# Seven-product (Winograd) blocks for part of the second MLP matmul, with a three-part FF split

A Trainium2 kernel in Tile, reviewed for correctness before it was run.

## The reference

~~~python
import math
import jax, jax.numpy as jnp
from jax import lax
import numpy as np
D_MODEL = 2048
BATCH = 1
SEQ = 256
DEPTH = 1
MIX_WIDTH = D_MODEL // 2
N_BRANCHES = 3
EPS = 1e-6
CHUNK = 128
GM_WIDTH = MIX_WIDTH
GM_GROUP_CH = 128
GM_GROUPS = GM_WIDTH // GM_GROUP_CH
S5_WIDTH = MIX_WIDTH
S5_GROUP_CH = 16
S5_GROUPS = S5_WIDTH // S5_GROUP_CH
S5_STATE = 64
DT_MIN = 1e-3
DT_MAX = 1e-1
SB_WIDTH = MIX_WIDTH
SB_HEAD_DIM = 128
SB_HEADS = SB_WIDTH // SB_HEAD_DIM
SB_BLOCK = 128
PROJ_COLS = 2 * GM_WIDTH + S5_WIDTH + 3 * SB_WIDTH + N_BRANCHES * D_MODEL
D_FF = 4 * D_MODEL
kernel_name = "hybrid_gated_gmlp_s5_stickbreak"
def rmsnorm(x, g):
    xf = x.astype(jnp.float32)
    y = xf * lax.rsqrt(jnp.mean(xf * xf, axis=-1, keepdims=True) + EPS)
    return (y * g.astype(jnp.float32)).astype(x.dtype)
def gmlp_mixer(uv, norm_g, w_s, b_s):
    bsz, seq, _ = uv.shape
    z = jax.nn.gelu(uv)
    u, v = jnp.split(z, 2, axis=-1)
    v = rmsnorm(v, norm_g)
    v = v.reshape(bsz, seq // CHUNK, CHUNK, GM_GROUPS, GM_GROUP_CH)
    w = jnp.tril(w_s)
    mixed = jnp.einsum('gts,bcsgh->bctgh', w, v) + jnp.transpose(b_s)[None, None, :, :, None]
    return u * mixed.reshape(bsz, seq, GM_WIDTH)
def s5_mixer(xin, lam_re, lam_im, log_dt, b_re, b_im, c_re, c_im, d, w_glu, b_glu):
    f32 = jnp.float32
    bsz, seq, _ = xin.shape
    u = xin.astype(f32).reshape(bsz, seq, S5_GROUPS, S5_GROUP_CH)
    lam_re = lam_re.astype(f32)
    lam_im = lam_im.astype(f32)
    b_re = b_re.astype(f32)
    b_im = b_im.astype(f32)
    dt = jnp.exp(log_dt.astype(f32))[:, None]
    mag = jnp.exp(lam_re * dt)
    ab_re = mag * jnp.cos(lam_im * dt)
    ab_im = mag * jnp.sin(lam_im * dt)
    den = lam_re * lam_re + lam_im * lam_im
    n_re = ab_re - 1.0
    n_im = ab_im
    k_re = (n_re * lam_re + n_im * lam_im) / den
    k_im = (n_im * lam_re - n_re * lam_im) / den
    bb_re = k_re[..., None] * b_re - k_im[..., None] * b_im
    bb_im = k_re[..., None] * b_im + k_im[..., None] * b_re
    bu_re = jnp.einsum('blgh,gph->blgp', u, bb_re)
    bu_im = jnp.einsum('blgh,gph->blgp', u, bb_im)
    a_re = jnp.broadcast_to(ab_re, bu_re.shape)
    a_im = jnp.broadcast_to(ab_im, bu_im.shape)
    def combine(e_i, e_j):
        ar_i, ai_i, br_i, bi_i = e_i
        ar_j, ai_j, br_j, bi_j = e_j
        return (ar_j * ar_i - ai_j * ai_i,
                ar_j * ai_i + ai_j * ar_i,
                ar_j * br_i - ai_j * bi_i + br_j,
                ar_j * bi_i + ai_j * br_i + bi_j)
    _, _, s_re, s_im = lax.associative_scan(combine, (a_re, a_im, bu_re, bu_im), axis=1)
    y = (jnp.einsum('blgp,ghp->blgh', s_re, c_re.astype(f32))
         - jnp.einsum('blgp,ghp->blgh', s_im, c_im.astype(f32)))
    y = y.reshape(bsz, seq, S5_WIDTH) + d.astype(f32) * xin.astype(f32)
    g = jax.nn.gelu(y)
    out = g * jax.nn.sigmoid(g @ w_glu.astype(f32) + b_glu.astype(f32))
    return out.astype(xin.dtype)
def stick_breaking_attention(q, k, v):
    f32 = jnp.float32
    seq = q.shape[2]
    scale = SB_HEAD_DIM ** -0.5
    outs = []
    for blk in range(seq // SB_BLOCK):
        t0 = blk * SB_BLOCK
        t1 = t0 + SB_BLOCK
        qb = q[:, :, t0:t1].astype(f32)
        kb = k[:, :, :t1].astype(f32)
        vb = v[:, :, :t1].astype(f32)
        z = jnp.einsum('bhtd,bhsd->bhts', qb, kb) * scale
        mask = jnp.arange(t1)[None, :] < jnp.arange(t0, t1)[:, None]
        log_1m = jnp.where(mask, jax.nn.log_sigmoid(-z), 0.0)
        after = lax.cumsum(log_1m, axis=3, reverse=True) - log_1m
        w = jnp.where(mask, jnp.exp(jax.nn.log_sigmoid(z) + after), 0.0)
        outs.append(jnp.einsum('bhts,bhsd->bhtd', w, vb))
    return jnp.concatenate(outs, axis=2).astype(q.dtype)
def setup_inputs(seed: int = 0) -> dict:
    key = jax.random.key(seed)
    ks = jax.random.split(key, 32)
    def nrm(k, shape, scale):
        return jax.random.normal(k, shape, jnp.float32) * scale
    x = nrm(ks[0], (BATCH, SEQ, D_MODEL), 1.0)
    norm1_g = 1.0 + nrm(ks[1], (DEPTH, D_MODEL), 0.05)
    w_in = nrm(ks[2], (DEPTH, D_MODEL, PROJ_COLS), D_MODEL ** -0.5)
    b_gate = nrm(ks[3], (DEPTH, N_BRANCHES, D_MODEL), 0.1)
    gm_norm_g = 1.0 + nrm(ks[4], (DEPTH, GM_WIDTH), 0.05)
    gm_w_s = nrm(ks[5], (DEPTH, GM_GROUPS, CHUNK, CHUNK), CHUNK ** -0.5)
    gm_b_s = 1.0 + nrm(ks[6], (DEPTH, GM_GROUPS, CHUNK), 0.1)
    s5_lambda_re = -0.5 + nrm(ks[7], (DEPTH, S5_GROUPS, S5_STATE), 0.01)
    s5_lambda_im = (math.pi * jnp.arange(S5_STATE, dtype=jnp.float32))[None, None, :] \
        + nrm(ks[8], (DEPTH, S5_GROUPS, S5_STATE), 0.01)
    s5_log_dt = jax.random.uniform(ks[9], (DEPTH, S5_GROUPS), jnp.float32,
                                   math.log(DT_MIN), math.log(DT_MAX))
    s5_b_re = nrm(ks[10], (DEPTH, S5_GROUPS, S5_STATE, S5_GROUP_CH), (2 * S5_GROUP_CH) ** -0.5)
    s5_b_im = nrm(ks[11], (DEPTH, S5_GROUPS, S5_STATE, S5_GROUP_CH), (2 * S5_GROUP_CH) ** -0.5)
    s5_c_re = nrm(ks[12], (DEPTH, S5_GROUPS, S5_GROUP_CH, S5_STATE), (2 * S5_STATE) ** -0.5)
    s5_c_im = nrm(ks[13], (DEPTH, S5_GROUPS, S5_GROUP_CH, S5_STATE), (2 * S5_STATE) ** -0.5)
    s5_d = nrm(ks[14], (DEPTH, S5_WIDTH), 1.0)
    s5_w_glu = nrm(ks[15], (DEPTH, S5_WIDTH, S5_WIDTH), S5_WIDTH ** -0.5)
    s5_b_glu = nrm(ks[16], (DEPTH, S5_WIDTH), 0.02)
    w_branch = nrm(ks[17], (DEPTH, N_BRANCHES, MIX_WIDTH, D_MODEL), MIX_WIDTH ** -0.5)
    w_out = nrm(ks[18], (DEPTH, D_MODEL, D_MODEL), D_MODEL ** -0.5)
    norm2_g = 1.0 + nrm(ks[19], (DEPTH, D_MODEL), 0.05)
    w_mlp_in = nrm(ks[20], (DEPTH, D_MODEL, D_FF), D_MODEL ** -0.5)
    w_mlp_out = nrm(ks[21], (DEPTH, D_FF, D_MODEL), D_FF ** -0.5)
    final_g = 1.0 + nrm(ks[22], (D_MODEL,), 0.05)
    return {"x": x, "norm1_g": norm1_g, "w_in": w_in, "b_gate": b_gate,
            "gm_norm_g": gm_norm_g, "gm_w_s": gm_w_s, "gm_b_s": gm_b_s,
            "s5_lambda_re": s5_lambda_re, "s5_lambda_im": s5_lambda_im, "s5_log_dt": s5_log_dt,
            "s5_b_re": s5_b_re, "s5_b_im": s5_b_im, "s5_c_re": s5_c_re, "s5_c_im": s5_c_im,
            "s5_d": s5_d, "s5_w_glu": s5_w_glu, "s5_b_glu": s5_b_glu,
            "w_branch": w_branch, "w_out": w_out, "norm2_g": norm2_g,
            "w_mlp_in": w_mlp_in, "w_mlp_out": w_mlp_out, "final_g": final_g}
def reference(x, norm1_g, w_in, b_gate, gm_norm_g, gm_w_s, gm_b_s,
              s5_lambda_re, s5_lambda_im, s5_log_dt, s5_b_re, s5_b_im, s5_c_re, s5_c_im,
              s5_d, s5_w_glu, s5_b_glu, w_branch, w_out, norm2_g,
              w_mlp_in, w_mlp_out, final_g):
    bsz, seq, _ = x.shape
    o_a = 2 * GM_WIDTH
    o_b = o_a + S5_WIDTH
    o_c = o_b + 3 * SB_WIDTH
    for l in range(DEPTH):
        h = rmsnorm(x, norm1_g[l])
        proj = h @ w_in[l]
        uv = proj[..., :o_a]
        s5_in = proj[..., o_a:o_b]
        qkv = proj[..., o_b:o_c].reshape(bsz, seq, 3, SB_HEADS, SB_HEAD_DIM)
        qkv = jnp.transpose(qkv, (2, 0, 3, 1, 4))
        gates = jax.nn.sigmoid(proj[..., o_c:].reshape(bsz, seq, N_BRANCHES, D_MODEL) + b_gate[l])
        y_a = gmlp_mixer(uv, gm_norm_g[l], gm_w_s[l], gm_b_s[l])
        y_b = s5_mixer(s5_in, s5_lambda_re[l], s5_lambda_im[l], s5_log_dt[l],
                       s5_b_re[l], s5_b_im[l], s5_c_re[l], s5_c_im[l],
                       s5_d[l], s5_w_glu[l], s5_b_glu[l])
        y_c = stick_breaking_attention(qkv[0], qkv[1], qkv[2])
        y_c = jnp.transpose(y_c, (0, 2, 1, 3)).reshape(bsz, seq, SB_WIDTH)
        ys = jnp.stack([y_a, y_b, y_c], axis=2)
        br = jnp.einsum('blnw,nwd->blnd', ys, w_branch[l])
        merged = jnp.sum(gates * br, axis=2)
        x = x + merged @ w_out[l]
        h2 = rmsnorm(x, norm2_g[l])
        x = x + jnp.square(jax.nn.relu(h2 @ w_mlp_in[l])) @ w_mlp_out[l]
    return rmsnorm(x, final_g)
_drawn_inputs = setup_inputs
def setup_inputs(seed=0):
    import zlib
    import numpy as np
    out = dict(_drawn_inputs(seed))
    spreads = {}
    factors = {'gm_norm_g': 5.006,
     's5_lambda_re': 64.0,
     's5_lambda_im': 45.24,
     's5_log_dt': 45.616,
     's5_b_re': 63.56,
     's5_b_im': 63.864,
     's5_c_re': 63.32,
     's5_c_im': 63.056,
     's5_b_glu': 51.375}
    for name, (base, spread) in spreads.items():
        noise = np.random.default_rng([zlib.crc32(name.encode()), seed]).standard_normal(out[name].shape)
        drawn = base * np.exp(spread * noise) if base else spread * noise
        out[name] = __import__('jax').numpy.asarray(drawn.astype(out[name].dtype))
    for name, factor in factors.items():
        out[name] = (out[name] * factor).astype(out[name].dtype)
    return out
~~~

## The kernel before

This version passed the check below.

Parts that the change does not touch are left out, as marked.

~~~python
import math
from contextlib import ExitStack
import numpy as np
import concourse.bass as bass
import concourse.tile as tile
from concourse import mybir
from concourse._compat import with_exitstack
F32 = mybir.dt.float32
F32R = mybir.dt.float32r
I32 = mybir.dt.int32
AF = mybir.ActivationFunctionType
ALU = mybir.AluOpType
AX = mybir.AxisListType
P = 128
D = 2048
T = 256
NT = T // P
KT = D // P
MIX = 1024
MT = MIX // P
FF = 8192
NPAIR = 32
EPS = 1e-6
NACT = 34
NWARM = 12
WIDE = ("u", "q", "k")
NRAW = 4
MANUAL = [getattr(mybir.EngineType, n) for n in ("PE", "DVE", "Activation", "SP")]
UNIT_NS = 2560.0
NCRED = 2
MAGIC = 12582912.0
C_G1, C_G2, C_GM, C_D, C_GLU = 0, 16, 32, 40, 48
NCOLS = 56
class Split:
    def __init__(self, ctx, nkt, name):
        self.ctx, self.name = ctx, name
        self.t = [None] * (nkt // 2)
    def pair(self, i):
        if self.t[i] is None:
            self.t[i] = self.ctx.a4([P, 2, 2, T], F32R, f"{self.name}{i}")
        return self.t[i]
    def hi(self, kt):
        return self.pair(kt // 2)[:, kt % 2, 0, :]
    def lo(self, kt):
        return self.pair(kt // 2)[:, kt % 2, 1, :]
    def both(self, kt):
        return self.pair(kt // 2)[:, kt % 2].rearrange("p h t -> p (h t)")
class Ctx:
    pass
class Metered:
    def __init__(self, eng):
        self.eng, self.spent = eng, 0.0
    def __getattr__(self, name):
        fn = getattr(self.eng, name)
        def call(*a, **kw):
            o = kw.get("out", a[0] if a else None)
            n = 1
            for d in o.shape[1:]:
                n *= d
            if name == "tensor_reduce":
                n = 16
            fast = name in ("tensor_scalar", "memset", "tensor_copy")
            self.spent += (180 if n <= 128 else 65) + n * (0.52 if fast else 1.042)
            return fn(*a, **kw)
        return call
@with_exitstack
def hybrid_trunk(
    ctx: ExitStack,
    tc: tile.TileContext,
    x: bass.AP,
    xT: bass.AP,
    w_in: bass.AP,
    w_wide: bass.AP,
    w_br: bass.AP,
    w_out: bass.AP,
    w_glu: bass.AP,
    w_m1: bass.AP,
    w_m2: bass.AP,
    cols: bass.AP,
    b_gate: bass.AP,
    final_g: bass.AP,
    gm_ws: bass.AP,
    gm_bs: bass.AP,
    s5_par: bass.AP,
    s5_b: bass.AP,
    s5_c: bass.AP,
    out: bass.AP,
):
    nc = tc.nc
    V, S, G, PE = Metered(nc.vector), nc.scalar, nc.gpsimd, nc.tensor
    ctx.enter_context(tc.manual_schedule(engines=set(MANUAL)))
    const = ctx.enter_context(tc.tile_pool(name="const", bufs=1))
    acts = ctx.enter_context(tc.tile_pool(name="acts", bufs=NACT))
    wraw = ctx.enter_context(tc.tile_pool(name="wraw", bufs=NRAW))
    whi = ctx.enter_context(tc.tile_pool(name="whi", bufs=4))
    wlo = ctx.enter_context(tc.tile_pool(name="wlo", bufs=4))
    s5w = ctx.enter_context(tc.tile_pool(name="s5w", bufs=2))
    ps_mm = ctx.enter_context(tc.tile_pool(name="ps_mm", bufs=2, space=bass.MemoryType.PSUM))
    ps_sd = ctx.enter_context(tc.tile_pool(name="ps_sd", bufs=4, space=bass.MemoryType.PSUM))
    env = Ctx()
    def a4(shape, dt, name):
        return acts.tile(shape, dt, tag="a4", name=name)
    env.a4 = a4
    def cst(shape, name, dt=F32):
        return const.tile(shape, dt, tag=name, name=name)
    def t2k(shape, name):
        return s5w.tile(shape, F32, tag="t2k", name=name)
    def side(name):
        return ps_sd.tile([P, 512], F32, tag="sd", name=name)
    units = []
    def add_units(src, g, k0, k1):
        r = []
        for ku in range(k0, k1):
            r.append(len(units))
            units.append(src[g, ku])
        return r
    plan = []
    for kind, i, g in (("s5", 0, 4), ("s5", 1, 5), ("q", 0, 6), ("k", 0, 8), ("v", 0, 10),
                       ("q", 1, 7), ("k", 1, 9), ("v", 1, 11),
                       ("vg", 0, 2), ("vg", 1, 3), ("u", 0, 0), ("u", 1, 1)):
        if kind in WIDE:
            g = 2 * (2 * WIDE.index(kind) + i)
            plan.append((kind, i, [add_units(w_wide, g + j, 0, 4) for j in range(2)]))
        else:
            plan.append((kind, i, add_units(w_in, g, 0, 8)))
    for d in range(4):
        for n in (2, 0):
            plan.append((f"gate{n}", d, add_units(w_in, 12 + 4 * n + d, 0, 8)))
            plan.append((f"br{n}", d, add_units(w_br[n], d, 0, 4)))
    for d in range(4):
        plan.append(("gate1", d, add_units(w_in, 12 + 4 + d, 0, 8)))
    for i in range(2):
        plan.append(("glu", i, add_units(w_glu, i, 0, 4)))
    for d in range(4):
        plan.append(("br1", d, add_units(w_br[1], d, 0, 4)))
    for i in range(4):
        plan.append(("out", i, add_units(w_out, i, 0, 8)))
    for q in range(4):
        for i in range(0, 8, 2):
            if (q, i) == (0, 0):
                ab = [add_units(w_m1, 0, 0, 3), add_units(w_m1, 1, 0, 3)]
                for j in range(2):
                    ab[j] += add_units(w_m1, j, 3, 4)
                plan.append(("m1", (q, i), ab))
            else:
                plan.append(("m1", (q, i), [add_units(w_m1, 8 * q + i + j, 0, 4) for j in range(2)]))
        for i in range(4):
            plan.append(("m2", (q, i), add_units(w_m2, i, 8 * q, 8 * q + 8)))
    raws, loaded = [], {}
    def dma_to(n, parts=1):
        while len(raws) <= min(n, len(units) - 1):
            u = len(raws)
            raw = wraw.tile([P, 2, 512], F32, tag="raw", name=f"raw{u}")
            w = 2 // parts
            for k in range(0, 2, w):
                nc.sync.dma_start(raw[:, k:k + w, :], units[u][:, k:k + w, :])
            raws.append(raw)
    nconv = [0]
    def conv_to(n, parts=1):
        while nconv[0] <= min(n, len(units) - 1):
            u = nconv[0]
            dma_to(u)
            raw = raws[u]
            raws[u] = None
            if u >= len(units) - 4:
                hi, lo = (a4([P, 2, 512], F32R, f"{n_}{u}") for n_ in ("hi", "lo"))
            else:
                hi = whi.tile([P, 2, 512], F32R, tag="hi", name=f"hi{u}")
                lo = wlo.tile([P, 2, 512], F32R, tag="lo", name=f"lo{u}")
            w = 2 // parts
            for j in range(parts):
                k = slice(j * w, j * w + w)
                S.copy(hi[:, k, :], raw[:, k, :])
                V.tensor_sub(lo[:, k, :], raw[:, k, :], hi[:, k, :].bitcast(F32))
            loaded[u] = (hi, lo)
            nconv[0] += 1
    BAR = "bar"
    tasks = []
    credit = [0.0]
    def pump():
        credit[0] = min(credit[0] + UNIT_NS - V.spent, NCRED * UNIT_NS)
        V.spent = 0.0
        for ent in list(tasks):
            while credit[0] > V.spent:
                try:
                    c = next(ent[1])
                except StopIteration:
                    tasks.remove(ent)
                    break
                if c == BAR:
                    break
    def drain(name):
        for ent in list(tasks):
            if ent[0] == name:
                for _ in ent[1]:
                    pass
                tasks.remove(ent)
    def spawn(name, gen, front=True):
        tasks.insert(0 if front else len(tasks), (name, gen))
    slot = [0]
    late = []
    def flush():
        due = [f for n, f in late if n <= slot[0]]
        late[:] = [e for e in late if e[0] > slot[0]]
        for f in due:
            f()
    def later(n, f):
        late.append((slot[0] + n, f))
    def begin_unit(u, lead):
        dma_to(u + 5)
        conv_to(u + lead)
        flush()
        return loaded.pop(u)
    def end_unit():
        pump()
        slot[0] += 1
    def two_banks(name):
        return ps_mm.tile([P, 2, 512], F32, tag="mm", name=name)
    def run_W(groups, src):
        steps = [(g, i) for g, (us, _) in enumerate(groups) for i in range(len(us) - 1)]
        steps += [(g, len(us) - 1) for g, (us, _) in enumerate(groups)]
        pts = {}
        for g, i in steps:
            us, evac = groups[g]
            if g not in pts:
                pts[g] = two_banks(f"mm{us[0]}")
            pt = pts[g]
            last = 4 * len(us) - 1
            hi, lo = (w.rearrange("p a (b c) -> p (a b) c", b=2) for w in begin_unit(us[i], 3))
            for nb in range(2):
                for k in range(4):
                    PE.matmul(pt[:, nb, :], lhsT=hi[:, k, nb * P:(nb + 1) * P], rhs=src.both(4 * i + k),
                              start=4 * i + k == 0, stop=False)
            for nb in range(2):
                for k in range(4):
                    PE.matmul(pt[:, nb, T:], lhsT=lo[:, k, nb * P:(nb + 1) * P], rhs=src.hi(4 * i + k),
                              start=False, stop=4 * i + k == last)
            if i == len(us) - 1:
                later(1, lambda pt=pt, evac=evac: evac(pt))
            end_unit()
    def wide_sum(ps, name):
        t = t2k([P, 2, T], name)
        S.copy(t, ps[:, :, T:])
        V.tensor_add(t, ps[:, :, :T], t)
        return t
    def run_T(us, src, evac, lead=3, mid=None, delay=1):
        pt = two_banks(f"mm{us[0]}")
        ps = [pt[:, b, :].rearrange("p (e t) -> p e t", e=2) for b in range(2)]
        nk = len(us)
        for i, u in enumerate(us):
            hi, lo = begin_unit(u, lead)
            order = [(nb, k) for nb in range(4) for k in range(2)]
            if u == 0:
                order.sort(key=lambda e: e[1])
            for n, (nb, k) in enumerate(order):
                po = ps[nb // 2][:, nb % 2, :]
                kt = 2 * i + k
                wh = hi[:, k, nb * P:(nb + 1) * P]
                PE.matmul(po, lhsT=wh, rhs=src.hi(kt), start=kt == 0 and nb % 2 == 0, stop=False)
                PE.matmul(po, lhsT=wh, rhs=src.lo(kt), start=False, stop=False)
                if n == 3 and mid is not None:
                    mid(i)
            for nb in range(4):
                po = ps[nb // 2][:, nb % 2, :]
                for k in range(2):
                    kt = 2 * i + k
                    PE.matmul(po, lhsT=lo[:, k, nb * P:(nb + 1) * P], rhs=src.hi(kt), start=False,
                              stop=kt == 2 * nk - 1 and nb % 2 == 1)
            if i == nk - 1:
                for b in range(2):
                    late.append((slot[0] + delay, lambda b=b: evac(b, ps[b])))
                flush()
            end_unit()
    def run_N(us, src, evac):
        pt = two_banks(f"mm{us[0]}")
        ps = [pt[:, tt, :] for tt in range(NT)]
        nk = len(us)
        for i, u in enumerate(us):
            hi, lo = begin_unit(u, 3)
            for part in range(2):
                for tt in range(NT):
                    for k in range(2):
                        kt = 2 * i + k
                        assert src.t[kt // 2] is not None
                        xh = src.hi(kt)[:, tt * P:(tt + 1) * P]
                        xl = src.lo(kt)[:, tt * P:(tt + 1) * P]
                        if part == 0:
                            PE.matmul(ps[tt], lhsT=xh, rhs=hi[:, k, :], start=kt == 0, stop=False)
                            PE.matmul(ps[tt], lhsT=xl, rhs=hi[:, k, :], start=False, stop=False)
                        else:
                            PE.matmul(ps[tt], lhsT=xh, rhs=lo[:, k, :], start=False,
                                      stop=kt == 2 * nk - 1)
            if i == nk - 1:
                for tt in range(NT):
                    late.append((slot[0] + 1, lambda tt=tt: evac(tt, ps[tt])))
            end_unit()
    def run_last(us, src, evac):
        w = []
        nk = len(us)
        for tt, c0, c1 in ((0, 0, 512), (1, 0, 256), (1, 256, 512)):
            po = side(f"mml{tt}_{c0}")[:, 0:c1 - c0]
            for kt in range(2 * nk):
                if kt % 2 == 0 and tt == 0:
                    w.append(begin_unit(us[kt // 2], 7))
                    slot[0] += 1
                hi, lo = (t[:, kt % 2, c0:c1] for t in w[kt // 2])
                xh = src.hi(kt)[:, tt * P:(tt + 1) * P]
                xl = src.lo(kt)[:, tt * P:(tt + 1) * P]
                PE.matmul(po, lhsT=xh, rhs=hi, start=kt == 0, stop=False)
                PE.matmul(po, lhsT=xh, rhs=lo, start=False, stop=False)
                PE.matmul(po, lhsT=xl, rhs=hi, start=False, stop=kt == 2 * nk - 1)
            evac(tt, c0, c1, po)
    def inv_rms(ss, n, name):
        w = ss.shape[1]
        s = cst([P, w], name + "_s")
        V.tensor_reduce(out=s, in_=ss, axis=AX.X, op=ALU.add)
        V.tensor_scalar(out=s, in0=s, scalar1=1.0 / n, scalar2=EPS, op0=ALU.mult, op1=ALU.add)
        r = cst([P, w], name + "_r")
        G.tensor_tensor(r, s, mhalf[:, 0:w], ALU.pow)
        return r
    def sumsq(src, acc, junk):
        S.activation(junk, src, AF.Square, accum_out=acc)
    def split1(dst, kt, src):
        S.copy(dst.hi(kt), src)
        V.tensor_sub(dst.lo(kt), src, dst.hi(kt).bitcast(F32))
    def split2(dst, i, src):
        t = dst.pair(i)
        S.copy(t[:, :, 0, :], src)
        V.tensor_sub(t[:, :, 1, :], src, t[:, :, 0, :].bitcast(F32))
    def transposes(chunk, half, name):
        pts = []
        for j in range(2):
            pt = side(f"{name}_{j}")
            for tt in range(NT):
                PE.transpose(pt[:, tt * P:(tt + 1) * P],
                             chunk[:, tt, (2 * half + j) * P:(2 * half + j + 1) * P], ident)
            pts.append(pt)
        return pts
    def split_scaled(pts, dst, kt0, gcol):
        for j, pt in enumerate(pts):
            kt = kt0 + j
            sc = colv[:, gcol + kt:gcol + kt + 1]
            S.activation(dst.hi(kt), pt[:, :T], AF.Copy, scale=sc)
            V.scalar_tensor_tensor(out=dst.lo(kt), in0=pt[:, :T], scalar=sc,
                                   in1=dst.hi(kt).bitcast(F32), op0=ALU.mult, op1=ALU.subtract)
    xt = [a4([P, NT, 512], F32, f"x{c}") for c in range(4)]
    xf = [a4([P, 4, T], F32, f"xf{c}") for c in range(4)]
    def load_xT(c, lo=0, hi=4):
        nc.sync.dma_start(xf[c][:, lo:hi, :], xT[c, :, lo:hi, :])
    def load_x(c):
        S.dma_start(xt[c], x[:, c * 512:(c + 1) * 512].rearrange("(a p) c -> p a c", p=P))
# ... lines 352 to 359 left out
    load_xT(3)
    mhalf = cst([P, NT], "mhalf")
    V.memset(mhalf, -0.5)
    S.copy(cst([P, NT], "warm"), mhalf)
    colv = cst([P, NCOLS], "colv")
    S.dma_start(colv, cols)
# ... lines 366 to 372 left out
    nones = cst([P, P], "nones", F32R)
    V.tensor_scalar(out=nones, in0=ones, scalar1=-1.0, scalar2=None, op0=ALU.mult)
    ntri = cst([P, P], "ntri", F32R)
    tri = t2k([P, P], "tri")
    G.affine_select(out=tri, in_=ones, pattern=[[-1, P]], compare_op=ALU.is_gt,
                    fill=0.0, base=0, channel_multiplier=1)
    V.tensor_scalar(out=ntri, in0=tri, scalar1=-1.0, scalar2=None, op0=ALU.mult)
    pw = side("pwarm")
    def warm(n):
# ... lines 382 to 423 left out
    def dve_exp(dst, src, name):
        sh = list(src.shape)
        def tmp(n, dt=F32):
            return s5w.tile(sh, dt, tag="e" + n, name=f"{name}_{n}", bufs=1)
# ... lines 428 to 448 left out
    def s5_prep():
# ... lines 450 to 493 left out
        t1 = s5w.tile([P, 2, NPAIR, 8], F32, tag="T1", name="et1", bufs=1)
        t2 = s5w.tile([P, 2, NPAIR, 8], F32, tag="T2", name="et2", bufs=1)
# ... lines 496 to 521 left out
    def s5_run():
        mag, kre, kim, e1, e16, e128 = (st[n] for n in ("mag", "kre", "kim", "e1", "e16", "e128"))
        bu_of, cks, cts, tab, py, pbs, tmp = {}, {}, {}, {}, {}, {}, {}
        def load_c(h):
            cts[h] = s5w.tile([P, 2, 4, 32], F32, tag="ct", name=f"ct{h}", bufs=1)
# ... lines 527 to 542 left out
        def make_ck(h):
            ct = cts.pop(h)
            ck = s5w.tile([P, 2, 4, 32], F32, tag="ck", name=f"ck{h}")
            u1 = s5w.tile([P, 2, 4, 32], F32, tag="T1", name=f"cu1_{h}", bufs=1)
            u2 = s5w.tile([P, 2, 4, 32], F32, tag="T2", name=f"cu2_{h}", bufs=1)
# ... lines 548 to 556 left out
        def table_a(ch):
            j0 = 2 * ch
            cs = tab[ch] = a4([P, 2, 2, T], F32, f"cs{ch}")
            t1 = s5w.tile([P, 2, 2, P], F32, tag="T1", name=f"tt1_{ch}", bufs=1)
            t2 = s5w.tile([P, 2, 2, P], F32, tag="T2", name=f"tt2_{ch}", bufs=1)
# ... lines 562 to 591 left out
        def rotate(cs, z, sign):
            t1 = s5w.tile([P, 2, 2, T], F32, tag="T1", name="rt1", bufs=1)
            t2 = s5w.tile([P, 2, 2, T], F32, tag="T2", name="rt2", bufs=1)
# ... lines 595 to 675 left out
    yc = Split(env, MT, "yc")
    def attention(half):
        scale = 1.0 / math.sqrt(P)
        fl = "p e b t -> p (e b t)"
        for hb in (2 * half, 2 * half + 1):
# ... lines 681 to 703 left out
            V.scalar_tensor_tensor(out=sf, in0=zf, scalar=0.0, in1=lf, op0=ALU.max, op1=ALU.add)
            sh, sl = (a4([P, 2, 3, P], F32R, f"sp{n}{hb}") for n in "hl")
            S.copy(sh, sp)
            V.scalar_tensor_tensor(out=zf, in0=zf, scalar=0.0, in1=lf, op0=ALU.min, op1=ALU.subtract)
            V.tensor_sub(sl, sp, sh.bitcast(F32))
            yield 2600
            yield BAR
            yield BAR
            pcs = []
            for e, h in enumerate(hs):
                pc = side(f"pc{h}")
                for n, s in enumerate((sh, sl)):
                    PE.matmul(pc[:, 0:T + P], lhsT=ntri, rhs=s[:, e].rearrange("p b t -> p (b t)"),
                              start=n == 0, stop=False)
                    PE.matmul(pc[:, P:T], lhsT=nones, rhs=s[:, e, 2, :], start=False, stop=n == 1)
                pcs.append(pc)
            yield BAR
            for e in range(2):
# ... lines 722 to 727 left out
            pys = []
            for e, h in enumerate(hs):
                p = side(f"pyc{h}")
                c0 = (h % 4) * P
                PE.matmul(p[:, 0:T], lhsT=v[:, 0, c0:c0 + P],
                          rhs=le[:, e, 0:2, :].rearrange("p b t -> p (b t)"), start=True, stop=False)
                PE.matmul(p[:, P:T], lhsT=v[:, 1, c0:c0 + P], rhs=le[:, e, 2, :], start=False, stop=True)
                pys.append(p)
            yield BAR
            for e, h in enumerate(hs):
                split1(yc, h, pys[e][:, 0:T])
            yield 700
    uT, vg = [None, None], [None, None]
    ya = Split(env, MT, "ya")
    gm = {}
    def gmlp_load():
        ws = a4([P, MT, P], F32, "ws")
        S.dma_start(ws, gm_ws)
        bs = a4([P, MT, P], F32, "bs")
        S.dma_start(bs, gm_bs.partition_broadcast(P))
        gm.update(ws=ws, bs=bs)
    def gmlp():
        ws, bs = gm["ws"], gm["bs"]
# ... lines 751 to 755 left out
        for g in range(2):
            for tt in range(NT):
                V.tensor_scalar(out=vg[g][:, tt, :], in0=vg[g][:, tt, :], scalar1=rv[:, tt:tt + 1],
                                scalar2=None, op0=ALU.mult)
            yield 700
        yield BAR
        while "u" not in gm:
            yield BAR
        for i in range(MT // 2):
            pm = side(f"pm{i}")
            pv = pm.rearrange("p (g c t) -> p g c t", g=2, c=NT)
            for e in range(2):
                g = 2 * i + e
                c0 = (g % 4) * P
                for c in range(NT):
                    PE.matmul(pv[:, e, c, :], lhsT=vg[g // 4][:, c, c0:c0 + P], rhs=ws[:, g, :],
                              start=True, stop=True)
            yield BAR
            m = t2k([P, 2, T], f"gmix{i}")
            for e in range(2):
                g = 2 * i + e
                V.scalar_tensor_tensor(out=m[:, e, :].rearrange("p (c t) -> p c t", c=NT), in0=pv[:, e],
                                       scalar=colv[:, C_GM + g:C_GM + g + 1],
                                       in1=bs[:, g:g + 1, :].to_broadcast([P, NT, P]),
                                       op0=ALU.mult, op1=ALU.add)
            g = 2 * i
            V.tensor_mul(m, m, uT[g // 4][:, g % 4:g % 4 + 2, :])
            yield 1300
            split2(ya, i, m)
            yield 600
    merged, gate, x2, st2, ffs, fg = {}, {}, [], {}, {}, []
    yb = Split(env, MT, "yb")
    ms = Split(env, KT, "ms")
    xs2 = Split(env, KT, "xz")
    def finish(tt):
        w = cst([P, 1], f"r3_{tt}")
        V.tensor_reduce(out=w, in_=ss3[:, tt:tt + 1, :], axis=AX.X, op=ALU.add)
        r = cst([P, 1], f"r3r_{tt}")
        G.tensor_tensor(r, w, mhalf[:, 0:1], ALU.pow)
        for c in range(4):
            v = (x2[c] if c < 3 else fg[4])[:, tt, :]
            V.tensor_scalar(out=v, in0=v, scalar1=r, scalar2=math.sqrt(D), op0=ALU.mult, op1=ALU.mult)
            nc.sync.dma_start(out[tt * P:(tt + 1) * P, c * 512:(c + 1) * 512], v)
    b2t = [P, 2, T]
    rb = rbc[:, None, :].to_broadcast(b2t)
    def do_proj(kind, i, us):
        dsts = {"s5": s5x, "q": qT, "k": kT, "u": uT}[kind]
        def ev(b, ps):
            if dsts[i] is None:
                dsts[i] = a4([P, 4, T], F32, f"{kind}{i}")
            dst = dsts[i]
            o = dst[:, 2 * b:2 * b + 2, :]
            V.tensor_mul(o, ps if kind == "s5" else wide_sum(ps, f"w{kind}{i}_{b}"), rb)
            if kind == "u":
                def act():
                    S.activation(o, o, AF.Gelu_apprx_tanh)
                    if i == 1 and b == 1:
                        gm["u"] = True
                later(1, act)
            if kind == "s5" and b == 1 and i == 1:
                spawn("s5", s5_go(), front=False)
        if kind == "s5":
            run_T(us, xs, ev)
        else:
            for j, u in enumerate(us):
                run_W([(u, lambda ps, j=j: ev(j, ps))], xs)
    def s5_go():
        while any(n == "s5p" for n, _ in tasks):
            yield BAR
        yield from s5_run()
    def do_nat(kind, i, us):
        dsts = vN if kind == "v" else vg
        def ev(tt, ps):
            if tt == 0:
                dsts[i] = a4([P, NT, 512], F32, f"{kind}{i}")
            dst = dsts[i]
            S.activation(dst[:, tt, :], ps, AF.Gelu_apprx_tanh if kind == "vg" else AF.Copy,
                         scale=r1[0][:, tt:tt + 1])
            if kind == "vg":
                sumsq(dst[:, tt, :], ssv[:, tt, i:i + 1], ps)
            if kind == "v" and tt == 1:
                spawn(f"att{i}", attention(i))
            if kind == "vg" and i == 1 and tt == 1:
                spawn("gmlp", gmlp())
        if kind == "vg" and i == 1:
            gmlp_load()
        run_N(us, xs, ev)
    def do_gate(n, d, us):
        gb = []
        def bias():
            gb.append(s5w.tile([P, 512], F32, tag="gb", name=f"gb{n}_{d}", bufs=1))
            S.dma_start(gb[0], b_gate[n, d * 512:(d + 1) * 512].partition_broadcast(P))
        later(3, bias)
        def ev(tt, ps):
            if tt == 0:
                gate[n, d] = a4([P, NT, 512], F32, f"gate{n}_{d}")
            gt = gate[n, d][:, tt, :]
            V.scalar_tensor_tensor(out=gt, in0=ps, scalar=r1[0][:, tt:tt + 1], in1=gb[0],
                                   op0=ALU.mult, op1=ALU.add)
            later(1 + tt, lambda: S.activation(gt, gt, AF.Sigmoid))
        run_N(us, xs, ev)
    def merged_T(d):
        for half in range(2):
            yield BAR
            pts = transposes(merged[d], half, f"mt{d}_{half}")
            yield BAR
            for j, pt in enumerate(pts):
                split1(ms, 4 * d + 2 * half + j, pt[:, :T])
            yield 900
    def do_branch(n, d, us):
        if n != 1:
            drain({2: "att1", 0: "gmlp"}[n])
        def ev(tt, ps):
            if n == 2:
                merged[d] = gate[n, d]
            g = gate[n, d][:, tt, :]
            m = merged[d][:, tt, :]
            V.tensor_mul(g, g, ps)
            if n != 2:
                V.tensor_add(m, m, g)
            if n == 1 and tt == 1:
                spawn(f"mt{d}", merged_T(d))
        run_N(us, {2: yc, 0: ya, 1: yb}[n], ev)
    def do_glu(i, us):
        if i == 0:
            drain("s5")
        def ev(b, ps):
            t = t2k([P, 2, T], f"glu{i}_{b}")
            for e in range(2):
                c = C_GLU + 4 * i + 2 * b + e
                S.activation(t[:, e, :], ps[:, e, :], AF.Sigmoid, bias=colv[:, c:c + 1])
            V.tensor_mul(t, t, s5x[i][:, 2 * b:2 * b + 2, :])
            split2(yb, 2 * i + b, t)
        run_T(us, gs, ev, delay=0)
    def do_out(c, us):
        t = a4([P, NT, 512], F32, f"x2_{c}")
        S.dma_start(t, x[:, c * 512:(c + 1) * 512].rearrange("(a p) c -> p a c", p=P))
        x2.append(t)
        def ev(tt, ps):
            V.tensor_add(t[:, tt, :], t[:, tt, :], ps)
            sumsq(t[:, tt, :], ss2[:, tt, c:c + 1], ps)
            if tt == 1:
                spawn(f"tr{c}", tr())
                if c == 3:
                    spawn("r2", rr(), front=False)
        def tr():
            for half in range(2):
                yield BAR
                pts = transposes(t, half, f"zt{c}_{half}")
                yield BAR
                split_scaled(pts, xs2, 4 * c + 2 * half, C_G2)
                yield 800
        def rr():
            r2 = inv_rms(ss2, D, "r2")
            rsq = st2["rsq"] = cst([P, NT], "rsq")
            yield BAR
            V.tensor_mul(rsq, r2, r2)
        run_N(us, ms, ev)
    def do_m1(q, i0, uss):
        if i0 == 0:
            ffs[q] = Split(env, 16, f"ff{q}_")
        def ev(ps, i):
            t = wide_sum(ps, f"relu{q}_{i}")
            def square():
                V.scalar_tensor_tensor(out=t, in0=t, scalar=0.0, in1=t, op0=ALU.max, op1=ALU.mult)
                split2(ffs[q], i, t)
            later(1, square)
        groups = [(us, lambda ps, i=i0 + j: ev(ps, i)) for j, us in enumerate(uss)]
        if (q, i0) == (0, 0):
            run_W(groups, xs2)
        else:
            for g in groups:
                run_W([g], xs2)
    def do_m2(q, c, us):
        if q == 3 and c == 0:
            for j in range(2):
                f = a4([P, 2, 512], F32, f"fg{j}")
                S.dma_start(f, final_g[j * 1024:(j + 1) * 1024].rearrange("(a c) -> a c", a=2)
                            .partition_broadcast(P))
                fg.extend((f[:, 0, :], f[:, 1, :]))
            fg.append(a4([P, NT, 512], F32, "last"))
        def ev_at(tt, c0, c1, ps):
            v = x2[c][:, tt, c0:c1]
            V.scalar_tensor_tensor(out=v, in0=ps, scalar=st2["rsq"][:, tt:tt + 1], in1=v,
                                   op0=ALU.mult, op1=ALU.add)
            if q == 3:
                part = c + (c0 > 0)
                sumsq(v, ss3[:, tt, part:part + 1], ps)
                V.tensor_mul(v if c < 3 else fg[4][:, tt, c0:c1], v, fg[c][:, c0:c1])
                if c == 3 and c1 == 512:
                    finish(tt)
        if (q, c) == (3, 3):
            run_last(us, ffs[q], ev_at)
        else:
            run_N(us, ffs[q], lambda tt, ps: ev_at(tt, 0, 512, ps))
    for kind, arg, us in plan:
        if kind == "s5" and arg == 0:
            x_half(0)
            conv_to(0, parts=2)
            def ev0(b, ps):
                V.tensor_mul(s5x[0][:, 2 * b:2 * b + 2, :], ps, rb)
            def mid0(i):
                if i == 0:
                    x_half(1)
                elif i in (1, 3, 5):
                    x_half(i + 1)
                    conv_to(i + 1)
                    x_half(i + 2)
                conv_to(max(i + 1, {4: 6, 5: 7, 6: 8, 7: 10}.get(i, 0)))
                if i in (2, 3, 4, 5):
                    load_x(i - 2)
                if i == 6:
                    spawn("rows", norm1_sums())
                if i == 7:
                    s5_load_b()
                    spawn("s5p", s5_prep(), front=False)
            run_T(us, xs, ev0, lead=0, mid=mid0, delay=8)
        elif kind in ("s5", "q", "k", "u"):
            do_proj(kind, arg, us)
        elif kind in ("v", "vg"):
            do_nat(kind, arg, us)
        elif kind.startswith("gate"):
            do_gate(int(kind[4]), arg, us)
        elif kind.startswith("br"):
            do_branch(int(kind[2]), arg, us)
        elif kind == "glu":
            do_glu(arg, us)
        elif kind == "out":
            do_out(arg, us)
        elif kind == "m1":
            do_m1(*arg, us)
        else:
            do_m2(*arg, us)
def _tiles(w):
    k, n = w.shape
    return np.ascontiguousarray(w.reshape(k // 256, 2, P, n // 512, 512).transpose(3, 0, 2, 1, 4))
def _tiles_T(w):
    k, n = w.shape
    t = np.ascontiguousarray(w.reshape(k // 512, 4, P, n // 256, 256).transpose(3, 0, 2, 1, 4))
    return t.reshape(n // 256, k // 512, P, 2, 512)
def _cols(v):
    return v.reshape(-1, P).T
def _layout(x, norm1_g, w_in, b_gate, gm_norm_g, gm_w_s, gm_b_s, s5_lambda_re, s5_lambda_im, s5_log_dt,
            s5_b_re, s5_b_im, s5_c_re, s5_c_im, s5_d, s5_w_glu, s5_b_glu, w_branch, w_out, norm2_g,
            w_mlp_in, w_mlp_out, final_g):
    a = {}
    a["x"] = x.reshape(T, D)
    a["xT"] = x.reshape(T, 4, 4, P).transpose(1, 3, 2, 0)
    a["w_in"] = _tiles(w_in[0])
    a["w_wide"] = _tiles_T(np.concatenate([w_in[0][:, c:c + MIX] for c in (0, 3 * MIX, 4 * MIX)], axis=1))
    a["w_br"] = np.stack([_tiles(w_branch[0, n]) for n in range(3)])
    a["w_out"] = _tiles(w_out[0])
    a["w_glu"] = _tiles(s5_w_glu[0])
    a["w_m1"] = _tiles_T(w_mlp_in[0])
    a["w_m2"] = _tiles(w_mlp_out[0])
    a["cols"] = np.concatenate([_cols(norm1_g[0]), _cols(norm2_g[0]), _cols(gm_norm_g[0]),
                                _cols(s5_d[0]), _cols(s5_b_glu[0])], axis=1)
    a["b_gate"] = b_gate[0]
    a["final_g"] = final_g
    a["gm_ws"] = gm_w_s[0].transpose(2, 0, 1)
    a["gm_bs"] = gm_b_s[0]
    def states(v):
        return v.reshape(NPAIR, P).T
    par = np.empty((P, 3, NPAIR), np.float32)
    par[:, 0] = states(s5_lambda_re[0])
    par[:, 1] = states(s5_lambda_im[0])
    par[:, 2] = states(np.broadcast_to(s5_log_dt[0][:, None], (64, 64)))
    a["s5_par"] = par
    b = np.zeros((4, 2, 16, 8, 2, 2, 64), np.float32)
    c = np.zeros((2, 64, 8, 2, 4, 2, 16), np.float32)
    for ri, (bb, cc) in enumerate(((s5_b_re, s5_c_re), (s5_b_im, s5_c_im))):
        bb = bb[0].reshape(8, 4, 2, 64, 16)
        cc = cc[0].reshape(8, 4, 2, 16, 64)
        for r in range(2):
            b[:, r, :, :, ri, r, :] = bb[:, :, r].transpose(1, 3, 0, 2)
            c[r, :, :, ri, :, r, :] = cc[:, :, r].transpose(3, 0, 1, 2)
    a["s5_b"] = b.reshape(P, 8, 2 * P)
    a["s5_c"] = c.reshape(P, 8, 2, 4, 32)
    return {n: np.ascontiguousarray(v) for n, v in a.items()}
def kernel(**inputs):
    import concourse.bacc as _bacc
    from concourse.bass_utils import run_bass_kernel_spmd as _run
    nc = _bacc.Bacc("TRN2", target_bir_lowering=False, num_devices=1)
    arrays = {f"in_{n}": v for n, v in _layout(**{n: np.asarray(v) for n, v in inputs.items()}).items()}
    args = {n[3:]: nc.dram_tensor(n, v.shape, mybir.dt.from_np(v.dtype), kind="ExternalInput").ap()
            for n, v in arrays.items()}
    args["out"] = nc.dram_tensor("out_0", (T, D), F32, kind="ExternalOutput").ap()
    with tile.TileContext(nc) as tc:
        hybrid_trunk(tc, **args)
    r = _run(nc, [arrays], core_ids=[0])
    return r.results[0]["out_0"].reshape(1, T, D)
~~~

## The change

The change cuts tensor-engine work in the second MLP matmul. Every fourth 256-row K unit is computed for two token halves and two 512-column blocks with Winograd's seven products instead of eight. Weight combinations are formed while units are converted, from a new host layout `w_seven`. Activation combinations are formed once per such unit, after the squared ReLU, and kept as split hi/lo tiles. The FF dimension is regrouped into parts of 12, 12 and 8 units, and the shared products are merged on VectorE before the residual add.

~~~diff
--- before.py
+++ after.py
@@ -28,8 +28,12 @@
 MANUAL = [getattr(mybir.EngineType, n) for n in ("PE", "DVE", "Activation", "SP")]
 UNIT_NS = 2560.0
 NCRED = 2
 MAGIC = 12582912.0
+PARTS = (12, 12, 8)
+FIRST = [sum(PARTS[:q]) for q in range(len(PARTS) + 1)]
+LAST = len(PARTS) - 1
+EVERY = 4
 C_G1, C_G2, C_GM, C_D, C_GLU = 0, 16, 32, 40, 48
 NCOLS = 56
 class Split:
     def __init__(self, ctx, nkt, name):
@@ -75,8 +79,9 @@
     w_out: bass.AP,
     w_glu: bass.AP,
     w_m1: bass.AP,
     w_m2: bass.AP,
+    w_seven: bass.AP,
     cols: bass.AP,
     b_gate: bass.AP,
     final_g: bass.AP,
     gm_ws: bass.AP,
@@ -106,9 +111,9 @@
     def t2k(shape, name):
         return s5w.tile(shape, F32, tag="t2k", name=name)
     def side(name):
         return ps_sd.tile([P, 512], F32, tag="sd", name=name)
-    units = []
+    units, seven = [], {}
     def add_units(src, g, k0, k1):
         r = []
         for ku in range(k0, k1):
             r.append(len(units))
@@ -134,23 +139,41 @@
     for d in range(4):
         plan.append(("br1", d, add_units(w_br[1], d, 0, 4)))
     for i in range(4):
         plan.append(("out", i, add_units(w_out, i, 0, 8)))
-    for q in range(4):
-        for i in range(0, 8, 2):
+    for q, nk in enumerate(PARTS):
+        for i in range(0, nk, 2):
+            g = FIRST[q] + i
             if (q, i) == (0, 0):
                 ab = [add_units(w_m1, 0, 0, 3), add_units(w_m1, 1, 0, 3)]
                 for j in range(2):
                     ab[j] += add_units(w_m1, j, 3, 4)
                 plan.append(("m1", (q, i), ab))
             else:
-                plan.append(("m1", (q, i), [add_units(w_m1, 8 * q + i + j, 0, 4) for j in range(2)]))
-        for i in range(4):
-            plan.append(("m2", (q, i), add_units(w_m2, i, 8 * q, 8 * q + 8)))
+                plan.append(("m1", (q, i), [add_units(w_m1, g + j, 0, 4) for j in range(2)]))
+        for h in range(2):
+            if (q, h) == (LAST, 1):
+                for c in (2, 3):
+                    plan.append(("m2", (q, c), add_units(w_m2, c, FIRST[q], FIRST[q + 1])))
+                continue
+            us = []
+            for k in range(nk):
+                ku = FIRST[q] + k
+                if k % EVERY == 0:
+                    n = len(units)
+                    units.extend((w_seven[h, ku // EVERY, 0], w_seven[h, ku // EVERY, 1], None))
+                    seven.update({n: "a", n + 1: "c", n + 2: "e"})
+                    us.append((n, n + 1, n + 2))
+                else:
+                    us.append([add_units(w_m2, 2 * h + c, ku, ku + 1)[0] for c in range(2)])
+            plan.append(("m2s", (q, h), us))
     raws, loaded = [], {}
     def dma_to(n, parts=1):
         while len(raws) <= min(n, len(units) - 1):
             u = len(raws)
+            if units[u] is None:
+                raws.append(None)
+                continue
             raw = wraw.tile([P, 2, 512], F32, tag="raw", name=f"raw{u}")
             w = 2 // parts
             for k in range(0, 2, w):
                 nc.sync.dma_start(raw[:, k:k + w, :], units[u][:, k:k + w, :])
@@ -161,8 +184,12 @@
             u = nconv[0]
             dma_to(u)
             raw = raws[u]
             raws[u] = None
+            if u in seven:
+                conv_seven(u, raw)
+                nconv[0] += 1
+                continue
             if u >= len(units) - 4:
                 hi, lo = (a4([P, 2, 512], F32R, f"{n_}{u}") for n_ in ("hi", "lo"))
             else:
                 hi = whi.tile([P, 2, 512], F32R, tag="hi", name=f"hi{u}")
@@ -173,8 +200,32 @@
                 S.copy(hi[:, k, :], raw[:, k, :])
                 V.tensor_sub(lo[:, k, :], raw[:, k, :], hi[:, k, :].bitcast(F32))
             loaded[u] = (hi, lo)
             nconv[0] += 1
+    part = {}
+    def split_unit(u, raw):
+        hi = whi.tile([P, 2, 512], F32R, tag="hi", name=f"hi{u}")
+        lo = wlo.tile([P, 2, 512], F32R, tag="lo", name=f"lo{u}")
+        S.copy(hi, raw)
+        V.tensor_sub(lo, raw, hi.bitcast(F32))
+        return hi, lo
+    def conv_seven(u, raw):
+        if seven[u] == "a":
+            part["a"] = raw
+            loaded[u] = split_unit(u, raw)
+        elif seven[u] == "c":
+            d = part["d"] = s5w.tile([P, 2, 512], F32, tag="T1", name=f"d{u}", bufs=1)
+            part["x"] = raw
+            V.tensor_sub(d, part["a"], raw[:, 0:1, :].to_broadcast([P, 2, 512]))
+            loaded[u] = split_unit(u, d)
+        else:
+            a, d, x = (part.pop(n) for n in "adx")
+            b = s5w.tile([P, 2, 512], F32R, tag="T2", name=f"b{u}", bufs=1)
+            S.copy(b[:, 0, :], x[:, 1, :])
+            V.tensor_sub(b[:, 1, :], x[:, 1, :], b[:, 0, :].bitcast(F32))
+            V.tensor_add(x[:, 0, :], d[:, 1, :], a[:, 0, :])
+            V.tensor_sub(x[:, 1, :], x[:, 1, :], x[:, 0, :])
+            loaded[u] = (*split_unit(u, x), b)
     BAR = "bar"
     tasks = []
     credit = [0.0]
     def pump():
@@ -293,8 +344,74 @@
             if i == nk - 1:
                 for tt in range(NT):
                     late.append((slot[0] + 1, lambda tt=tt: evac(tt, ps[tt])))
             end_unit()
+    def run_seven(us, src, forms, evac):
+        top, bot = two_banks(f"top{us[0][0]}"), two_banks(f"bot{us[0][0]}")
+        bank = {(t, c): p[:, c, :] for t, p in enumerate((top, bot)) for c in range(2)}
+        for n in (1, 5, 7, 6):
+            bank[n] = side(f"p{n}_{us[0][0]}")
+        triples = sum(len(u) == 3 for u in us)
+        left = {b: 6 * (len(us) - triples) for b in bank if b not in (1, 5, 6, 7)}
+        for b in (1, 5, 6, 7, (0, 0), (0, 1), (1, 0)):
+            left[b] = left.get(b, 0) + 3 * triples
+        begun = set()
+        def mm(b, x, w):
+            left[b] -= 1
+            PE.matmul(bank[b], lhsT=x, rhs=w, start=b not in begun, stop=left[b] == 0)
+            begun.add(b)
+        def half(kt, t):
+            return tuple(x[:, t * P:(t + 1) * P] for x in (src.hi(kt), src.lo(kt)))
+        def form(k, f):
+            return tuple(forms[k][:, f, e, :] for e in range(2))
+        def product(b, x, w):
+            mm(b, x[0], w[0])
+            mm(b, x[1], w[0])
+            mm(b, x[0], w[1])
+        def std(u, k, c, t, w):
+            for part in range(2):
+                for e in range(2):
+                    xh, xl = half(2 * k + e, t)
+                    if part == 0:
+                        mm((t, c), xh, w[0][:, e, :])
+                        mm((t, c), xl, w[0][:, e, :])
+                    else:
+                        mm((t, c), xh, w[1][:, e, :])
+        shared = max(k for k, u in enumerate(us) if len(u) == 3)
+        for k, u in enumerate(us):
+            if len(u) == 3:
+                a = begin_unit(u[0], 3)
+                product(1, half(2 * k, 0), [w[:, 0, :] for w in a])
+                end_unit()
+                d = begin_unit(u[1], 3)
+                product(5, form(k, 0), [w[:, 0, :] for w in d])
+                product(7, form(k, 2), [w[:, 1, :] for w in d])
+                product((0, 1), form(k, 3), [w[:, 1, :] for w in a])
+                end_unit()
+                hi, lo, b = begin_unit(u[2], 3)
+                product((0, 0), half(2 * k + 1, 0), (b[:, 0, :], b[:, 1, :]))
+                product(6, form(k, 1), (hi[:, 0, :], lo[:, 0, :]))
+                product((1, 0), half(2 * k + 1, 1), (hi[:, 1, :], lo[:, 1, :]))
+                if k == shared:
+                    later(1, lambda: evac[0](bank))
+                end_unit()
+            elif k < len(us) - 1:
+                for c in range(2):
+                    w = begin_unit(u[c], 3)
+                    for t in range(NT):
+                        std(u[c], k, c, t, w)
+                    end_unit()
+            else:
+                w0 = begin_unit(u[0], 3)
+                std(u[0], k, 0, 0, w0)
+                end_unit()
+                w1 = begin_unit(u[1], 2)
+                std(u[1], k, 1, 0, w1)
+                std(u[0], k, 0, 1, w0)
+                std(u[1], k, 1, 1, w1)
+                later(1, lambda: evac[1](top, bot))
+                end_unit()
+        assert not any(left.values())
     def run_last(us, src, evac):
         w = []
         nk = len(us)
         for tt, c0, c1 in ((0, 0, 512), (1, 0, 256), (1, 256, 512)):
@@ -782,9 +899,9 @@
             V.tensor_mul(m, m, uT[g // 4][:, g % 4:g % 4 + 2, :])
             yield 1300
             split2(ya, i, m)
             yield 600
-    merged, gate, x2, st2, ffs, fg = {}, {}, [], {}, {}, []
+    merged, gate, x2, st2, ffs, fg, forms = {}, {}, [], {}, {}, [], {}
     yb = Split(env, MT, "yb")
     ms = Split(env, KT, "ms")
     xs2 = Split(env, KT, "xz")
     def finish(tt):
@@ -912,43 +1029,77 @@
             V.tensor_mul(rsq, r2, r2)
         run_N(us, ms, ev)
     def do_m1(q, i0, uss):
         if i0 == 0:
-            ffs[q] = Split(env, 16, f"ff{q}_")
+            ffs[q] = Split(env, 2 * PARTS[q], f"ff{q}_")
+            forms[q] = {}
         def ev(ps, i):
             t = wide_sum(ps, f"relu{q}_{i}")
             def square():
                 V.scalar_tensor_tensor(out=t, in0=t, scalar=0.0, in1=t, op0=ALU.max, op1=ALU.mult)
                 split2(ffs[q], i, t)
+                if i % EVERY == 0:
+                    later(1, sums)
+            def sums():
+                f = t2k([P, 4, P], f"sums{q}_{i}")
+                V.scalar_tensor_tensor(out=f[:, 0, :], in0=t[:, 0, P:], scalar=-1.0, in1=t[:, 1, P:],
+                                       op0=ALU.mult, op1=ALU.subtract)
+                V.scalar_tensor_tensor(out=f[:, 1, :], in0=f[:, 0, :], scalar=-1.0, in1=t[:, 0, :P],
+                                       op0=ALU.mult, op1=ALU.subtract)
+                V.tensor_sub(f[:, 2, :], t[:, 0, :P], t[:, 0, P:])
+                V.tensor_sub(f[:, 3, :], t[:, 1, :P], f[:, 1, :])
+                fs = forms[q][i] = a4([P, 4, 2, P], F32R, f"form{q}_{i}")
+                S.copy(fs[:, :, 0, :], f)
+                V.tensor_sub(fs[:, :, 1, :], f, fs[:, :, 0, :].bitcast(F32))
             later(1, square)
         groups = [(us, lambda ps, i=i0 + j: ev(ps, i)) for j, us in enumerate(uss)]
         if (q, i0) == (0, 0):
             run_W(groups, xs2)
         else:
             for g in groups:
                 run_W([g], xs2)
+    def load_fg():
+        for j in range(2):
+            f = a4([P, 2, 512], F32, f"fg{j}")
+            S.dma_start(f, final_g[j * 1024:(j + 1) * 1024].rearrange("(a c) -> a c", a=2)
+                        .partition_broadcast(P))
+            fg.extend((f[:, 0, :], f[:, 1, :]))
+        fg.append(a4([P, NT, 512], F32, "last"))
+    def add_m2(q, c, tt, c0, c1, ps):
+        v = x2[c][:, tt, c0:c1]
+        V.scalar_tensor_tensor(out=v, in0=ps, scalar=st2["rsq"][:, tt:tt + 1], in1=v,
+                               op0=ALU.mult, op1=ALU.add)
+        if q == LAST:
+            n = c + (c0 > 0)
+            sumsq(v, ss3[:, tt, n:n + 1], ps)
+            V.tensor_mul(v if c < 3 else fg[4][:, tt, c0:c1], v, fg[c][:, c0:c1])
+            if c == 3 and c1 == 512:
+                finish(tt)
     def do_m2(q, c, us):
-        if q == 3 and c == 0:
-            for j in range(2):
-                f = a4([P, 2, 512], F32, f"fg{j}")
-                S.dma_start(f, final_g[j * 1024:(j + 1) * 1024].rearrange("(a c) -> a c", a=2)
-                            .partition_broadcast(P))
-                fg.extend((f[:, 0, :], f[:, 1, :]))
-            fg.append(a4([P, NT, 512], F32, "last"))
-        def ev_at(tt, c0, c1, ps):
-            v = x2[c][:, tt, c0:c1]
-            V.scalar_tensor_tensor(out=v, in0=ps, scalar=st2["rsq"][:, tt:tt + 1], in1=v,
-                                   op0=ALU.mult, op1=ALU.add)
-            if q == 3:
-                part = c + (c0 > 0)
-                sumsq(v, ss3[:, tt, part:part + 1], ps)
-                V.tensor_mul(v if c < 3 else fg[4][:, tt, c0:c1], v, fg[c][:, c0:c1])
-                if c == 3 and c1 == 512:
-                    finish(tt)
-        if (q, c) == (3, 3):
-            run_last(us, ffs[q], ev_at)
+        if c == 3:
+            run_last(us, ffs[q], lambda tt, c0, c1, ps: add_m2(q, c, tt, c0, c1, ps))
         else:
-            run_N(us, ffs[q], lambda tt, ps: ev_at(tt, 0, 512, ps))
+            run_N(us, ffs[q], lambda tt, ps: add_m2(q, c, tt, 0, 512, ps))
+    def do_m2s(q, h, us):
+        if q == LAST:
+            load_fg()
+        r = [a4([P, 2, 512], F32, f"m2r{q}{h}{t}") for t in range(NT)]
+        def ev_shared(bank):
+            p1, p12 = r[0][:, 0, :], r[0][:, 1, :]
+            p21, p22 = r[1][:, 0, :], r[1][:, 1, :]
+            S.copy(p1, bank[1])
+            S.copy(p12, bank[5])
+            V.tensor_add(p21, bank[6], p1)
+            V.tensor_add(p12, p12, p21)
+            V.tensor_add(p22, bank[7], p12)
+            V.tensor_add(p21, bank[7], p21)
+        def ev(top, bot):
+            V.tensor_add(r[0], top, r[0])
+            V.tensor_add(r[1], bot, r[1])
+            for t in range(NT):
+                for c in range(2):
+                    later(1 + t, lambda t=t, c=c: add_m2(q, 2 * h + c, t, 0, 512, r[t][:, c, :]))
+        run_seven(us, ffs[q], forms[q], (ev_shared, ev))
     for kind, arg, us in plan:
         if kind == "s5" and arg == 0:
             x_half(0)
             conv_to(0, parts=2)
@@ -983,8 +1134,10 @@
         elif kind == "out":
             do_out(arg, us)
         elif kind == "m1":
             do_m1(*arg, us)
+        elif kind == "m2s":
+            do_m2s(*arg, us)
         else:
             do_m2(*arg, us)
 def _tiles(w):
     k, n = w.shape
@@ -1007,8 +1160,11 @@
     a["w_out"] = _tiles(w_out[0])
     a["w_glu"] = _tiles(s5_w_glu[0])
     a["w_m1"] = _tiles_T(w_mlp_in[0])
     a["w_m2"] = _tiles(w_mlp_out[0])
+    b = a["w_m2"].reshape(2, 2, -1, P, 2, 512)[:, :, ::EVERY]
+    a["w_seven"] = np.stack([np.stack([b[:, r, :, :, 0], b[:, 1 - r, :, :, 1]], axis=3) for r in range(2)],
+                            axis=2)
     a["cols"] = np.concatenate([_cols(norm1_g[0]), _cols(norm2_g[0]), _cols(gm_norm_g[0]),
                                 _cols(s5_d[0]), _cols(s5_b_glu[0])], axis=1)
     a["b_gate"] = b_gate[0]
     a["final_g"] = final_g
~~~

## The check

The check is the build for the chip, then a run in the instruction-level simulator with its race detector on. The run must end, and the outputs must be finite and agree with the reference within bounds. The ways it can end:

A. it passes
B. a data race: two accesses to the same memory (SBUF, PSUM or DRAM) that nothing orders, a PSUM bank conflict among them
C. a semaphore race: a wait that different increments can meet, or an increment or clear that is not ordered with a wait and can change what the wait sees
D. deadlock or hang: instructions wait on each other for ever, whether the build finds the cycle, the simulator stops, or the run times out
E. NaN or inf turns up in an output or on the way
F. wrong values: finite, but they differ from the reference by more than the check allows
G. a read of memory that was never written or still holds another tile's data, or an access out of bounds
H. the build refuses the kernel: no space, an operand or instruction that the hardware rules do not allow, or a check of the builder such as low-precision accumulation
I. the chip stops the program with an error

## The review, before the run

**Algebra.** With `t[:, e, half]` as A, `sums` gives f0 = -(A21+A22), f1 = S2, f2 = S3 and f3 = A12-S2. `w_seven[h, j, 0]` is (B11, B22) and `[.., 1]` is (B12, B21). `d` is therefore (-T1, T3), and `x` becomes (T2, B21-T2 = -T4). The two minus signs cancel in product 5, and -P4 goes directly into bank (1,0). `ev_shared` and `ev` yield C11, C12, C21 and C22 correctly. Safe.

**Indices.** `FIRST` is 0, 12, 24, 32, all multiples of 4, so `ku // EVERY` runs 0..7 and matches `[::EVERY]`. `forms[q][i]` has keys 0, 4, 8, the same k that `run_seven` uses. Safe.

**Accumulation flags.** Each key of `bank` is a whole PSUM bank, and `start=b not in begun` fires once per bank. `left` counts 6 per standard unit and 3 per triple, which matches the calls made. (1,1) gets only standard work. Safe.

**PSUM rings.** `run_seven` takes both `ps_mm` slots and all four `ps_sd` slots. The previous evacuation is emitted by the flush in the first `begin_unit`, before `top` is first written in the second unit. `ev_shared` runs well before the next call. Safe.

**Weight rings.**
- Raw tiles: where each `begin_unit` before it has lead 3, holding `a` and `x` until the "e" conversion gives at most 4 live, equal to `NRAW`.
- `whi`/`wlo`: `a` is kept into the second unit while conversion reaches `u0+4`, a fifth tile on 4 slots. ACT stalls until PE has read `d`'s hi tile in `product(7, ...)`, but PE needs nothing issued after that copy. This is a stall, not a cycle.
- `T1` and `T2` have one buffer each, with uses strictly in sequence.

**`a4` ring.** 12 ff + 3 forms + 8 `xs2` + 4 `x2` + 2 `r` = 29 of 34. The last part is smaller. Safe.

**The `t2k` ring.** This is the place to trust least. `s5w` has `bufs=2` and `t2k` does not override it, so two slots exist. `wide_sum` takes one for `t`. `sums` now takes another for `f`, and still reads `t` after `f` is first written.

For ordinary groups, four slots apart, this fits: `t` and `f` are the only live pair. The first pair is different. For `(q, i0) == (0, 0)`, `run_W(groups, xs2)` puts the final units of both groups in consecutive slots. Let group 0 end in slot s:

- s+1: `ev(0)` writes t0 (first slot) and queues `square` 0 for s+2. Group 1 then ends and queues its evacuation for s+2.
- s+2: `square` 0 runs and queues `sums` 0 for s+3. Next `ev(1)` writes t1 (second slot) and queues `square` 1 for s+3.
- s+3: `late` holds `sums` 0 first and `square` 1 second. `f = t2k(...)` is a third tile of the tag.

The first write of `f` is `V.scalar_tensor_tensor(out=f[:, 0, :], in0=t[:, 0, P:], ...)`. It needs t0 or t1 released.

t0 is read by that same instruction, and last by `V.tensor_sub(f[:, 3, :], t[:, 1, :P], f[:, 1, :])`, so it cannot be free. t1 is freed only after `square` 1, whose VectorE instructions are issued after `sums` 0.

VectorE is in `MANUAL`, so `manual_schedule` keeps its code order and `square` 1 cannot move ahead. Neither slot can ever be released, so this is a cycle over slots that the build should find. The old code had only t0 and t1 live here, so it fitted.

**Numerics.** Combinations are formed in fp32 and split hi/lo like the rest. The extra cancellation is mild. `w_seven` is a plain copy of weights. No NaN source was found.

**Race and unwritten reads.** All buffers are Tile tiles with tracked dependencies. `r[0]` and `r[1]` are fully written in `ev_shared` before `ev`, and forms are written before `run_seven`.

Chances: A 7%, B 1%, C 0.5%, D 86%, E 0.5%, F 2%, G 1%, H 1.5%, I 0.5%.

Forecast: D.

## The result

The version deadlocked.

~~~text
DeadlockException: Deadlock detected!
Tile sums0_0_7760 (needed by I-7761, InstTensorScalarPtr from kernel.py::68) is waiting for a slot of tag 't2k' of pool 's5w' (bufs=2); all of that tag's slots are held by relu0_0_7705, relu0_1_7735.
Tile raw297_7833 (needed by I-7834, InstDMACopy from kernel.py::179) is waiting for a slot of tag 'raw' of pool 'wraw' (bufs=4); all of that tag's slots are held by raw293_7725, raw294_7754, raw295_7788, raw296_7810.
If the tiles on a line above must be live at the same time, raise bufs= for their tag or give some of them another tag.
  line 1199, in kernel: with tile.TileContext(nc) as tc:
~~~

## The repair

A later version passed the same check. Against the failing version:

~~~diff
--- before.py
+++ after.py
@@ -1034,19 +1034,19 @@
             forms[q] = {}
         def ev(ps, i):
             t = wide_sum(ps, f"relu{q}_{i}")
             def square():
                 V.scalar_tensor_tensor(out=t, in0=t, scalar=0.0, in1=t, op0=ALU.max, op1=ALU.mult)
                 split2(ffs[q], i, t)
                 if i % EVERY == 0:
                     later(1, sums)
             def sums():
-                f = t2k([P, 4, P], f"sums{q}_{i}")
+                f = s5w.tile([P, 4, P], F32, tag="gb", name=f"sums{q}_{i}", bufs=1)
                 V.scalar_tensor_tensor(out=f[:, 0, :], in0=t[:, 0, P:], scalar=-1.0, in1=t[:, 1, P:],
                                        op0=ALU.mult, op1=ALU.subtract)
                 V.scalar_tensor_tensor(out=f[:, 1, :], in0=f[:, 0, :], scalar=-1.0, in1=t[:, 0, :P],
                                        op0=ALU.mult, op1=ALU.subtract)
                 V.tensor_sub(f[:, 2, :], t[:, 0, :P], t[:, 0, P:])
                 V.tensor_sub(f[:, 3, :], t[:, 1, :P], f[:, 1, :])
                 fs = forms[q][i] = a4([P, 4, 2, P], F32R, f"form{q}_{i}")
                 S.copy(fs[:, :, 0, :], f)
                 V.tensor_sub(fs[:, :, 1, :], f, fs[:, :, 0, :].bitcast(F32))
~~~

## Why

**The fault.** `t2k` allocates `s5w.tile(shape, F32, tag="t2k", name=name)` from a pool opened with `bufs=2`, so the tag has two slots. The change adds another user, `f = t2k([P, 4, P], f"sums{q}_{i}")`, which must be live together with `t`. For the first pair of groups, a second `t` is live as well.

**The unit count.** The units before the MLP number 96 (projections) + 96 (gates and branches 2 and 0) + 32 (gate 1) + 8 (glu) + 16 (branch 1) + 32 (out) = 280. The `(0, 0)` entry is therefore units 280–287. `run_W(groups, xs2)` ends group 0 in unit 286 and group 1 in unit 287. Each `begin_unit(u, 3)` loads to u+5, converts to u+3, then flushes:

- Unit 287: `ev` 0 writes `relu0_0` and queues `square` 0.
- Unit 288: loads `raw293`. `square` 0 queues `sums` 0; then `ev` 1 writes `relu0_1` and queues `square` 1.
- Unit 289: loads `raw294`. The flush calls `sums` 0 first and `square` 1 second.

**Waiter and holders.** In code order both holders, `relu0_0` and `relu0_1`, come first, then the waiter `sums0_0`, then `square` 1.

The first write of `sums0_0` needs a slot. `relu0_0` is still read by that instruction and by the ones after it, up to `V.tensor_sub(f[:, 3, :], t[:, 1, :P], f[:, 1, :])`. `relu0_1` is last used in `square` 1, whose VectorE work stands behind the waiter. `MANUAL` includes DVE, so that order is kept. Each release therefore needs the waiter to run first, which is the first line of the tool message.

**The second line is a consequence.** `raw293` is converted by `conv_to(293)` in unit 290, and that conversion includes a `V.tensor_sub` behind the blocked VectorE instruction. `raw297` is loaded in unit 292 and needs a slot held by `raw293`–`raw296`. The raw ring is not the cause.

**The repair.** One line changes: `f = s5w.tile([P, 4, P], F32, tag="gb", name=f"sums{q}_{i}", bufs=1)`. The two `relu` tiles now have `t2k` to themselves.

The `gb` tag held gate-bias tiles of `[P, 512]`, the same 512 fp32 per partition. In the lines shown its only other user is `do_gate`, whose last evacuation is emitted in the first glu unit, before branch 1 and out. One buffer is enough, because the `sums` calls of a part are at least four groups apart. Each `f` is last read by its own `S.copy` and `V.tensor_sub`, which wait for no later `f`.

This cures the cycle: fewer tiles need the tag at once, and no check is bypassed. The repaired version passed with everything else unchanged. The seven-product algebra, the weight conversion, the `run_seven` banks and the `w_seven` layout therefore have nothing to do with the failure.

Two other changes should break the same cycle, both not run. One is a third `t2k` buffer, whose fit in SBUF cannot be judged from the lines shown. The other is `later(2, sums)`, which puts `square` 1 ahead of `sums` 0.

## On a chip

The build raised the exception, so no program existed to run on a chip. Had the same order and slot waits been emitted, VectorE would wait on work queued behind itself. The Trainium skill's page "PSUM — Partial Sum Buffer" calls the VectorE queue strict FIFO, so a hang would be expected; that is an inference, not run.

## The review in hindsight

The review was right in letter and cause. The deciding step was treating the first pair apart from ordinary groups: "The first pair is different. For `(q, i0) == (0, 0)`, `run_W(groups, xs2)` puts the final units of both groups in consecutive slots."

It then walked the `late` list slot by slot and found "`late` holds `sums` 0 first and `square` 1 second". It named the two holders and the waiter that the tool later printed. It closed the way out by noting that DVE is in `MANUAL`, so `square` 1 cannot move ahead.

The doubts it closed, on the raw ring and the fifth `whi` tile, agree with the repaired version's pass. It did not follow the blocked VectorE queue on to the loads. That step would have predicted the `raw297` line, but the verdict did not need it.

## What to carry to other kernels

When a deferred step takes a new scratch tile from a shared tag, list the tiles of that tag live at its first write, at the place where deferred steps of two groups overlap most closely, not only in the steady state. If the last use of a holder stands behind the waiter on an engine kept in code order, waiting cannot free that holder's slot. When a deadlock report names several tags, check whether one blocked engine explains the others before enlarging any ring.
